# A change to a kernel

A Trainium2 kernel in Tile for eight cores. Each change is traced through the code before it is run; then its result is given, and at the end why.

## The inputs

From the reference program:

~~~python
D_MODEL = 1024
BATCH = 1
SEQ = 256
DEPTH = 2
HG_HEADS = 4
HG_DK = 128
HG_DV = 128
HG_WIDTH = HG_HEADS * HG_DV
HG_CHUNK = 64
DA_HEADS = 4
DA_HEAD_DIM = 64
DA_V_DIM = 2 * DA_HEAD_DIM
DA_WIDTH = DA_HEADS * DA_V_DIM
Q_BLOCK = 128
D_FF = 2816
N_EXPERTS = 8
TOP_K = 2
D_FF_EXPERT = 3584
N_DENSE = (DEPTH + 1) // 2
N_MOE = DEPTH // 2
ADA_CHUNKS = 6
EPS = 1e-6
IN_SIZES = (HG_HEADS * HG_DK, HG_HEADS * HG_DK, HG_WIDTH, HG_WIDTH,
            DA_HEADS * 2 * DA_HEAD_DIM, DA_HEADS * 2 * DA_HEAD_DIM, DA_WIDTH,
            D_MODEL, D_MODEL)
D_IN = sum(IN_SIZES)
kernel_name = "hybrid_hgrn2_diffattn_moe_adaln"
_drawn_inputs = setup_float32
def setup_float32(seed: int = 0) -> dict:
    key = jax.random.key(0)
    ks = jax.random.split(key, 24)
    f32 = jnp.float32
    D = D_MODEL
    def nrm(k, shape, scale):
        return jax.random.normal(k, shape, f32) * scale
    def gain(k, shape):
        return 1.0 + 0.05 * jax.random.normal(k, shape, f32)
    return {
        "x": nrm(ks[0], (BATCH, SEQ, D), 1.0),
        "c": nrm(ks[1], (BATCH, D), 1.0),
        "ada_w": nrm(ks[2], (DEPTH, D, ADA_CHUNKS * D), 0.5 * D ** -0.5),
        "ada_b": nrm(ks[3], (DEPTH, ADA_CHUNKS * D), 0.02),
        "norm_mix_g": gain(ks[4], (DEPTH, D)),
        "norm_ffn_g": gain(ks[5], (DEPTH, D)),
        "w_in": nrm(ks[6], (DEPTH, D, D_IN), D ** -0.5),
        "hgrn_lb_logits": nrm(ks[7], (DEPTH, HG_HEADS * HG_DK), 0.5),
        "hgrn_norm_g": gain(ks[8], (DEPTH, HG_DV)),
        "da_qnorm_g": gain(ks[9], (DEPTH, DA_HEAD_DIM)),
        "da_knorm_g": gain(ks[10], (DEPTH, DA_HEAD_DIM)),
        "da_lambda": nrm(ks[11], (DEPTH, 4, DA_HEAD_DIM), 0.1),
        "da_subln_g": gain(ks[12], (DEPTH, DA_V_DIM)),
        "w_branch_a": nrm(ks[13], (DEPTH, HG_WIDTH, D), HG_WIDTH ** -0.5),
        "w_branch_b": nrm(ks[14], (DEPTH, DA_WIDTH, D), DA_WIDTH ** -0.5),
        "w_out": nrm(ks[15], (DEPTH, D, D), D ** -0.5),
        "ffn_w1": nrm(ks[16], (N_DENSE, D, D_FF), D ** -0.5),
        "ffn_w3": nrm(ks[17], (N_DENSE, D, D_FF), D ** -0.5),
        "ffn_w2": nrm(ks[18], (N_DENSE, D_FF, D), D_FF ** -0.5),
        "moe_router": nrm(ks[19], (N_MOE, D, N_EXPERTS), D ** -0.5),
        "moe_w1": nrm(ks[20], (N_MOE, N_EXPERTS, D, D_FF_EXPERT), D ** -0.5),
        "moe_w3": nrm(ks[21], (N_MOE, N_EXPERTS, D, D_FF_EXPERT), D ** -0.5),
        "moe_w2": nrm(ks[22], (N_MOE, N_EXPERTS, D_FF_EXPERT, D), D_FF_EXPERT ** -0.5),
    }
def setup_float32(seed=0):
    import zlib
    import numpy as np
    out = dict(_drawn_inputs(seed))
    spreads = {}
    factors = {'hgrn_norm_g': 4.492,
     'da_qnorm_g': 5.262,
     'da_knorm_g': 4.406,
     'da_lambda': 2.669,
     'da_subln_g': 4.607}
    for name, (base, spread) in spreads.items():
        noise = np.random.default_rng([zlib.crc32(name.encode()), seed]).standard_normal(out[name].shape)
        drawn = base * np.exp(spread * noise) if base else spread * noise
        out[name] = __import__('jax').numpy.asarray(drawn.astype(out[name].dtype))
    for name, factor in factors.items():
        out[name] = (out[name] * factor).astype(out[name].dtype)
    return out
def setup_inputs():
    return {k: jnp.asarray(v).astype(jnp.bfloat16) for k, v in setup_float32(0).items()}
~~~

## The kernel

This version passes the check below. Parts that the changes do not touch are left out, as marked.

~~~python
import math
import numpy as np
import ml_dtypes
import concourse.bass as bass
from concourse import mybir
G8 = [list(range(8))]
BF = mybir.dt.bfloat16
FH = mybir.dt.float16
F32 = mybir.dt.float32
I32 = mybir.dt.int32
A = mybir.ActivationFunctionType
O = mybir.AluOpType
# ... lines 13 to 61 left out
def kernel(tc, ins, outs):
    nc = tc.nc
    V, S, P, T = nc.vector, nc.scalar, nc.gpsimd, nc.tensor
    out = outs[0]
    pid = nc.partition_id()
# ... lines 67 to 69 left out
    with tc.sbuf_pool(name="cst", bufs=1) as cst, \
# ... lines 71 to 73 left out
        def psum(dt=F32):
            return pp.tile([128, 512 if dt == F32 else 1024], dt, name="psb", tag="psb")
        def after(inst, marker):
            if marker is not None:
                tc.add_manual_dep(inst.ins, marker.ins.name, mybir.DependencyInfo(mybir.DependencyClass.Sync, mybir.DependencyReason.DATA),
                                  reason="weight stream pacing")
        acts, pend = [], []
        def order_only(inst, prev):
            tc.add_manual_dep(inst.ins, prev.ins.name, mybir.DependencyInfo(mybir.DependencyClass.NoSync, mybir.DependencyReason.SCHED_ONLY),
                              reason="activation table order")
        def act(*a, **kw):
            inst = S.activation(*a, **kw)
            for p in pend:
                order_only(inst, p)
            acts.append(inst)
            if len(acts) > 3:
                pend.clear()
            return inst
# ... lines 92 to 107 left out
        def kp(ap):
            return ap.rearrange("(k p) c -> p k c", p=128)
# ... lines 110 to 112 left out
        def piece(key, off, n, c, src, parts=128):
            pieces.append((key, off, n, c, src, parts))
        def add_ada(l):
            src = kp(ins["ada_w"][l])
            for h in range(2):
                piece(f"ada{l}{h}", 0, 4, 768, src[:, 4 * h:4 * h + 4])
        def add_win(l):
            src = kp(ins["w_in"][l])
            base = (pid % 4) * 128 + (pid // 4) * 2048
            for j in (1, 0, 2, 3):
                piece(f"wA{l}", 1024 * j, 8, 128, src[:, :, bass.ds(base + 512 * j, 128)])
            for j in range(2):
                piece(f"wB{l}", 1024 * j, 8, 128, src[:, :, bass.ds(pid * 128 + 3584 + 1024 * j, 128)])
        def add_out(l):
# ... lines 127 to 132 stand in the diff
        piece("f1", 0, 8, 352, kp(ins["ffn_w1"][0]))
        piece("f3", 0, 8, 352, kp(ins["ffn_w3"][0]))
# ... lines 135 to 146 stand in the diff
                piece(f"d{c}", 2048 * h, 2, 1024, kp(ins["moe_w2"][0, 0, r0:r0 + 256]))
        ptr = [0]
        def stream(n, marker=None):
            for _ in range(n):
                if ptr[0] >= len(pieces):
                    return
                key, off, k, c, src, parts = pieces[ptr[0]]
                if key not in ring_tiles and len(order) >= RING and order[len(order) - RING] not in consumed:
                    return
                ptr[0] += 1
                dst = view(key, k, c, off)
                if parts < 128:
                    dst = dst[0:parts]
                after(nc.sync.dma_start(out=dst, in_=src), marker)
# ... lines 161 to 166 left out
        nc.sync.dma_start(out=crow[:], in_=ins["c"][0].rearrange("(k p) -> k p", p=128))
        nc.scalar.dma_start(out=cB[:], in_=tb_b[:, :])
        stream(1)
        R_AB, R_NM, R_NF, R_HG, R_SL, R_LB, R_QN, R_KN, R_LV = 8, 20, 36, 52, 54, 56, 58, 60, 62
        nc.scalar.dma_start(out=rows[8:20, :], in_=ins["ada_b"].rearrange("l (j p) -> (l j) p", p=128))
        nc.scalar.dma_start(out=rows[20:36, :], in_=ins["norm_mix_g"].rearrange("l (j p) -> (l j) p", p=128))
        nc.scalar.dma_start(out=rows[36:52, :], in_=ins["norm_ffn_g"].rearrange("l (j p) -> (l j) p", p=128))
        stream(1)
        xes = tc.sbuf_pool(name="entry", bufs=1)
        xe = xes.__enter__()
        xt = xe.tile([128, 2, 1024], BF, name="xt")
# ... lines 178 to 197 stand in the diff
        iota1 = cB[:, 384:512]
        maskt = cB[:, 512:704].rearrange("p (l t) -> p l t", t=32)
# ... lines 200 to 202 left out
        ones = onest[:]
# ... lines 204 to 207 left out
        idh = cst.tile([128, 128], FH, name="idh")
        V.tensor_copy(idh[:], ident)
        cF = cst.tile([128, 128], F32, name="cF")
        P.tensor_copy(cF[:], ident)
        vec = cst.tile([128, 128], F32, name="vec")
        ps = psum(dt=BF)
        T.transpose(ps[:, 0:8], crow[:], ident[0:8, 0:8])
        tmp = cst.tile([128, 4, 8], F32, name="cst_tmp")
        V.tensor_copy(tmp[:, 3], ps[:, 0:8])
        act(tmp[:, 0], tmp[:, 3], A.Exp, scale=-1.0)
        V.tensor_scalar(tmp[:, 1], tmp[:, 0], 1e18, 1.0, O.min, O.add)
        V.reciprocal(tmp[:, 2], tmp[:, 1])
        cs = cst.tile([128, 8], FH, name="cs")
        V.tensor_tensor(cs[:], tmp[:, 3], tmp[:, 2], O.mult)
        ps = psum(dt=BF)
        T.transpose(ps[:, 0:128], rows[:], ident)
        V.tensor_copy(vec[:, 8:52], ps[:, 8:52])
        onehot = cst.tile([128, 8], F32, name="onehot")
        V.tensor_copy(onehot[:], cP[:, 0:8])
        agt = {}
        for n, sh, dt in (("ada0", [128, 8, 6], F32), ("ada1", [128, 8, 6], F32), ("o", [128, 8, 256], FH), ("y", [128, 8, 256], FH),
                          ("x", [128, 8, 154], F32), ("f", [128, 8, 256], BF)):
            agt[n] = wk.tile(sh, dt, name="ag_" + n)
        agv = {n: agt[n][:] for n in ("ada0", "ada1", "o", "y", "f")}
        agv["x"] = agt["x"][:, :, 0:130]
        agv["r"] = agt["x"][:]
        agv["m"] = agt["f"][:].rearrange("p r (t c) -> p r t c", t=2)
        agv["z"] = agt["o"][:].bitcast(BF).rearrange("p r f -> p (r f)").rearrange("p (t d) -> p t d", t=2)
        nsem = 13
        with tc.collective(replica_groups=G8, shared_outs=[t[:] for t in agt.values()], sems=nsem) as cc:
            sem_i = [0]
            def gather(name, src, repeat="R p f -> S p R f", rearrange=None, sizes=None):
                sem = cc.sems[sem_i[0]]
                sem_i[0] += 1
                dst = agv[name]
                if rearrange:
                    inc = cc.remote_dma_broadcast_einops(dst, src, remote_sem=sem, rearrange=rearrange)
                else:
# ... lines 246 to 252 stand in the diff
                        for k in range(4):
                            T.matmul(ps[:, 6 * h + j:6 * h + j + 1], view(f"ada{l}{h}", 4, 768)[:, k, 128 * j:128 * j + 128],
                                     cs[:, 4 * h + k:4 * h + k + 1], start=k == 0, stop=k == 3)
                done(f"ada{l}0", f"ada{l}1")
                mine = wk.tile([128, 6], F32, name="ada_m", tag=f"ada_m{l}")
                adb = wk.tile([128, 6], F32, name="ada_b", tag=f"ada_b{l}")
# ... lines 259 to 264 stand in the diff
                V.scalar_tensor_tensor(res[:, 1], fv[:, 4], 1.0, vec[:, R_NF + 8 * l:R_NF + 8 * l + 8], O.add, O.mult)
                shb = cst.tile([128, 2, 8], FH, name=f"shb{l}")
                V.tensor_copy(shb[:], fv[:, 0:4:3])
                own_t = cst.tile([128, 5, 8], F32, name=f"ownt{l}")
                oh = onehot[:].unsqueeze(1).broadcast_to([128, 2, 8])
                V.tensor_tensor(own_t[:, 0:2], res[:], oh, O.mult)
                V.tensor_tensor(own_t[:, 2:4], fv[:, 2:6:3], oh, O.mult)
                V.tensor_tensor(own_t[:, 4], fv[:, 3], onehot[:], O.mult)
# ... lines 273 to 279 stand in the diff
            for t in range(2):
                act(xsq[:], xt[:, t], A.Square, accum_out=st[:, t:t + 1])
            act(st[:, 2:4], st[:, 0:2], A.Ln, scale=1.0 / 1024, bias=epst[:])
            act(st[:, 2:4], st[:, 2:4], A.Exp, scale=-0.5)
# ... lines 284 to 305 stand in the diff
            lvv = vec[:, R_LV:R_LV + 8].rearrange("p (l b) -> p l b", b=2)
            lamp = cst.tile([128, 4], F32, name="lamp")
# ... lines 308 to 312 left out
            for i in range(2):
                T.matmul(ps[:, 0:4], ones, lampb[:, i], start=i == 0, stop=i == 1)
            lams = cst.tile([128, 4], F32, name="lams")
            act(lams[:], ps[:, 0:4], A.Exp)
            nlam = cst.tile([128, 2], F32, name="nlam")
            lam_init = [0.8 - 0.6 * math.exp(-0.3 * l) for l in range(2)]
            gq = cst.tile([128, 2], F32, name="gq")
            gsl = cst.tile([128, 2], F32, name="gsl")
            V.tensor_scalar(gq[:], vec[:, R_QN:R_QN + 2], 0.125, None, O.mult)
            for l in range(2):
                V.tensor_tensor(nlam[:, l:l + 1], lams[:, 2 * l + 1:2 * l + 2], lams[:, 2 * l:2 * l + 1], O.subtract)
                V.tensor_scalar(nlam[:, l:l + 1], nlam[:, l:l + 1], -lam_init[l], None, O.add)
                V.tensor_scalar(gsl[:, l:l + 1], vec[:, R_SL + l:R_SL + l + 1], 1.0 - lam_init[l], None, O.mult)
            lb = cst.tile([128, 4], F32, name="lb")
            V.tensor_tensor(lb[:, 0:1], vec[:, R_LB:R_LB + 1], vec[:, R_LB + 1:R_LB + 2], O.subtract)
            act(lb[:, 1:2], lb[:, 0:1], A.Exp)
            V.tensor_scalar(lb[:, 1:2], lb[:, 1:2], 1.0, None, O.add)
            V.reciprocal(lb[:, 2:3], lb[:, 1:2])
            V.tensor_scalar(lb[:, 3:4], lb[:, 2:3], -1.0, 1.0, O.mult, O.add)
            lnp = cst.tile([128, 1], F32, name="lnp")
            act(lnp[:], lb[:, 3:4], A.Ln)
            def rstd_from(dst, src, n):
                act(dst, src, A.Ln, scale=1.0 / n, bias=epst[:])
                return act(dst, dst, A.Exp, scale=-0.5)
            def bcast_rstd(full, tag):
                tot = wk.tile([128, 2], F32, name="tot", tag="tot" + tag)
                V.tensor_reduce(tot[:], full[:, :, 128:130].rearrange("p r t -> p t r"), X, O.add)
                rstd_from(tot[:], tot[:], 1024)
                rep = wk.tile([128, 2, 128], FH, name="rep", tag="rep")
                V.tensor_copy(rep[:], tot[:].unsqueeze(2).broadcast_to([128, 2, 128]))
                ps = psum()
                for t in range(2):
                    T.matmul(ps[:, 128 * t:128 * t + 128], rep[:, t], idh[:], start=True, stop=True)
                R = wk.tile([128, 256], F32, name="R", tag="R")
                act(R[:], ps[:, 0:256], A.Copy)
                return R
            def send_x(a_own):
                pay = wk.tile([128, 130], F32, name="pay", tag="pay")
                V.tensor_scalar(pay[:].bitcast(FH)[:, 0:256], xr[:], a_own, None, O.mult)
                sq = wk.tile([128, 256], BF, name="sqx", tag="sqx")
                act(sq[:], xr[:], A.Square)
                ps = psum()
                for t in range(2):
# ... lines 356 to 366 stand in the diff
            def mixer(l, hsrc, R, bias_sh):
# ... lines 368 to 375 stand in the diff
                if R is not None:
                    psb = psum()
                    for j in range(6):
                        for k in range(8):
# ... lines 380 to 385 stand in the diff
                    first = None
                    for k in range(8):
# ... lines 388 to 390 left out
                def block_ev(j, ps):
                    if R is None:
                        act(dst[j], ps[:, 0:256], A.Copy)
                    else:
                        t = wk.tile([128, 256], F32, name="evt", tag=f"evt{j % 2}")
                        V.tensor_tensor(t[:], ps[:, 0:256], R[:], O.mult)
                        act(dst[j], t[:], A.Identity, bias=bias[:, j:j + 1])
                mk = None
                for j in (1, 0, 2, 3):
                    ps, m = block_mm(j)
                    block_ev(j, ps)
                    mk = mk or m
                done(f"wA{l}")
# ... lines 404 to 410 stand in the diff
                with cmp.Else():
# ... lines 412 to 421 stand in the diff
                mk = None
                for k in range(4):
                    m = T.matmul(psA[:, 0:256], wpa[:, k], oall[:, k], start=k == 0, stop=k == 3)
                    mk = mk or m
                psB = psum()
                for k in range(4, 8):
                    T.matmul(psB[:, 0:256], wpa[:, k], oall[:, k], start=k == 4, stop=k == 7)
                ya = wk.tile([128, 2, 256], F32, name="ya", tag="ya")
                V.tensor_tensor(ya[:, 0], psA[:, 0:256], sg[:, 0], O.mult)
# ... lines 431 to 438 stand in the diff
                    m = T.matmul(ps[:, 0:256], wo[:, k], yall[:, k], start=k == 0, stop=k == 7)
# ... lines 440 to 446 stand in the diff
                ps = psum()
                T.matmul(ps[:, 0:256], lhsT, sq[:], start=True, stop=True)
                rs = wk.tile([128, 256], F32, name="hrs", tag="hrs" + tag)
                rstd_from(rs[:], ps[:, 0:256], n)
                V.scalar_tensor_tensor(dst, o, gain, rs[:], O.mult, O.mult)
                return ps
            def hg_body(l, pj, qk, vb, op, wk):
                z, g = pj[:, 0], pj[:, 1]
                a = wk.tile([128, 4, 256], F32, name="hga")
                na, e, ln, ls = a[:, 0], a[:, 1], a[:, 2], a[:, 3]
                V.scalar_tensor_tensor(na, z, -1.0, z, O.mult, O.min)
                act(e, na, A.Exp)
                act(ln, e, A.Ln, bias=1.0)
# ... lines 460 to 463 left out
                act(f[:], ls, A.Exp)
                if l == 0:
                    V.tensor_tensor_scan(b2[:, 1], onesf[:], ls, 0.0, O.mult, O.add)
                    V.tensor_tensor(kd[:], ls, z, O.subtract)
                    act(qk[:, 0], kd[:], A.Exp)
                else:
                    V.tensor_tensor(kd[:], ls, z, O.subtract)
                    V.tensor_scalar(f[:], f[:], lb[:, 3:4], lb[:, 2:3], O.mult, O.add)
                    V.tensor_scalar(f[:], f[:], 1e-18, None, O.max)
                    act(ls, f[:], A.Ln)
                    act(qk[:, 0], kd[:], A.Exp, bias=lnp[:])
                    V.tensor_tensor_scan(b2[:, 1], onesf[:], ls, 0.0, O.mult, O.add)
                V.tensor_scalar(b2[:, 0], b2[:, 1], -1.0, None, O.mult)
                D = wk.tile([128, 7, 256], F32, name="hgD")
                F = wk.tile([128, 7, 256], FH, name="hgF")
                Wl = wk.tile([128, 8, 256], FH, name="hgW")
                def halves(tile, h, mid):
                    n = 128 // h
                    if mid:
                        return bass.AP(tile[:].tensor, h - 1, [[512, 128], [2 * h, n], [256, 2], [0, h]])
                    return bass.AP(tile[:].tensor, 0, [[512, 128], [2 * h, n], [256 + h, 2], [1, h]])
                def lv(t, i, h):
                    return t[:, i].rearrange("p (n a b) -> p n a b", a=2, b=h)
                hs = [B // 2 for B in LV]
                for i in range(7):
# ... lines 489 to 495 stand in the diff
                STt = wk.tile([128, 384], FH, name="hgST")
                P.memset(STt[:], 0.0)
                psv = psum(dt=FH)
                for t in range(2):
                    T.transpose(psv[:, 128 * t:128 * t + 128], vb[:, 128 * t:128 * t + 128], idh[:])
                vt = wk.tile([128, 2, 128], FH, name="vt_h")
                V.tensor_copy(vt[:], psv[:, 0:256].rearrange("p (t c) -> p t c", t=2))
                psS = psum()
                T.matmul(psS[:, 0:128], Wl[:, 0, 0:128], Wl[:, 0, 128:256], start=True, stop=True)
                act(STt[:, 128:256], psS[:, 0:128], A.Copy)
                for t in range(2):
                    o0 = 128 * t
                    T.matmul(psS[0:64, 128 + 64 * t:192 + 64 * t], Wl[:, 1, o0:o0 + 64], Wl[:, 1, o0 + 64:o0 + 128], start=True, stop=True)
                for t in range(2):
                    for hh in range(2):
                        o0 = 128 * t + 64 * hh
                        T.matmul(psS[64 * hh:64 * hh + 32, 256 + 32 * t:288 + 32 * t], Wl[:, 2, o0:o0 + 32], Wl[:, 2, o0 + 32:o0 + 64], start=True, stop=True)
                Sv = STt[:].rearrange("p (a c) -> p a c", a=3)[:, 0:3:2]
                act(Sv[0:64, :, 64:128], psS[0:64, 128:256].rearrange("p (a c) -> p a c", a=2), A.Copy)
                for hh in range(2):
                    act(Sv[64 * hh:64 * hh + 32, :, 64 * hh + 32:64 * hh + 64],
                        psS[64 * hh:64 * hh + 32, 256:320].rearrange("p (a c) -> p a c", a=2), A.Copy)
                psG = psum()
                Gv = psG[:, 0:384].rearrange("p (l t c) -> p l t c", l=6, t=2)
                for i in (5, 0, 1, 2, 3, 4):
                    for j in range(8):
                        pr = slice(32 * (j % 4), 32 * (j % 4) + 32)
                        cr = slice(32 * j, 32 * j + 32)
                        if i == 5:
                            lh, rh = qk[:, 0, cr], qk[:, 1, cr]
                        elif i == 4:
                            lh, rh = qk[:, 0, cr], Wl[:, 7, cr]
# ... lines 528 to 532 left out
                Gr = wk.tile([128, 2, 32], FH, name="hgGr")
                with nc.allow_low_precision(reason="the masks are disjoint: one term of each sum is not zero"):
                    V.tensor_reduce(Gr[:], Gm[:].rearrange("p l t c -> p t c l"), X, O.add)
                Sd = wk.tile([128, 2, 128], FH, name="hgSd")
# ... lines 537 to 543 stand in the diff
                T.matmul(pso[:, 128:256], vt[:, 1], STt[:, 256:384], start=False, stop=False)
                for t in range(2):
                    T.matmul(pso[:, 128 * t:128 * t + 128], vt[:, t], Sd[:, t], start=False, stop=t == 1)
                sq = wk.tile([128, 256], BF, name="hsqh")
                act(sq[:], pso[:, 0:256], A.Square)
                og = wk.tile([128, 256], F32, name="og_h")
                V.scalar_tensor_tensor(og[:], pso[:, 0:256], vec[:, R_HG + l:R_HG + l + 1], gs[:], O.mult, O.mult)
                ps = psS
                T.matmul(ps[:, 0:256], ones, sq[:], start=True, stop=True)
                rs = wk.tile([128, 256], F32, name="hrsh")
                rstd_from(rs[:], ps[:, 0:256], 128)
                V.tensor_tensor(op[:], og[:], rs[:], O.mult)
            def da_body(l, pj, qk, vb, op, wk):
                qn = wk.tile([128, 256], FH, name="qn")
                kn = wk.tile([128, 256], FH, name="kn")
                psk = head_norm(wk, pj[:, 0], 64, bones, vec[:, R_KN + l:R_KN + l + 1], kn[:], "k")
                psq = head_norm(wk, qk[:, 1], 64, bones, gq[:, l:l + 1], qn[:], "q")
                psv = psum(dt=FH)
                for t in range(2):
                    T.transpose(psv[:, 128 * t:128 * t + 128], vb[:, 128 * t:128 * t + 128], idh[:])
                vt = wk.tile([128, 2, 128], FH, name="vt_d")
                V.tensor_copy(vt[:], psv[:, 0:256].rearrange("p (t c) -> p t c", t=2))
                sc = wk.tile([128, 2, 384], F32, name="sc")
                mx = wk.tile([128, 4], F32, name="mx")
                lsum = wk.tile([128, 4], F32, name="lsum")
                pe = wk.tile([128, 2, 384], F32, name="pexp")
                for c in range(2):
                    pr = slice(64 * c, 64 * c + 64)
                    ps = psum()
                    T.matmul(ps[:, 0:128], qn[pr, 0:128], kn[pr, 0:128], start=True, stop=True)
                    T.matmul(ps[:, 128:384], qn[pr, 128:256], kn[pr, :], start=True, stop=True)
                    V.tensor_tensor(sc[:, c], ps[:, 0:384], abias, O.add)
                    for i in range(2):
                        cr = slice(128 * i, 128 + 256 * i)
                        V.tensor_reduce(mx[:, 2 * c + i:2 * c + i + 1], sc[:, c, cr], X, O.max, negate=True)
                        act(pe[:, c, cr], sc[:, c, cr], A.Exp, bias=mx[:, 2 * c + i:2 * c + i + 1],
# ... lines 580 to 583 left out
                w = wk.tile([128, 384], FH, name="wda")
                for i in range(2):
                    cr = slice(128 * i, 128 + 256 * i)
                    V.tensor_scalar(pe[:, 1, cr], pe[:, 1, cr], rl[:, 2 + i:3 + i], None, O.mult)
                    V.scalar_tensor_tensor(w[:, cr], pe[:, 0, cr], rl[:, i:i + 1], pe[:, 1, cr], O.mult, O.add)
                psw = psum(dt=FH)
                for i in range(3):
                    T.transpose(psw[:, 128 * i:128 * i + 128], w[:, 128 * i:128 * i + 128], idh[:])
                wT = wk.tile([128, 384], FH, name="wT")
                V.tensor_copy(wT[:], psw[:, 0:384])
                pso = psk
                T.matmul(pso[:, 0:256], vt[:, 0], wT[:, 0:256], start=True, stop=False)
                T.matmul(pso[:, 128:256], vt[:, 1], wT[:, 256:384], start=False, stop=True)
                sq = wk.tile([128, 256], BF, name="hsqo")
                act(sq[:], pso[:, 0:256], A.Square)
                ps = psq
                T.matmul(ps[:, 0:256], ones, sq[:], start=True, stop=True)
                og = wk.tile([128, 256], F32, name="og_d")
                V.tensor_scalar(og[:], pso[:, 0:256], gsl[:, l:l + 1], None, O.mult)
                rs = wk.tile([128, 256], F32, name="hrso")
# ... lines 604 to 617 stand in the diff
                return view(("f1", "f3")[i], 8, 352)
            psb = psum()
            for i in range(2):
                for j in range(3):
                    for k in range(8):
                        T.matmul(psb[0:cw[j], 3 * i + j:3 * i + j + 1], fw(i)[:, k, 128 * j:128 * j + cw[j]], AD0["shb"][:, 1, k:k + 1],
# ... lines 624 to 628 left out
            with tc.sbuf_pool(name="ffp", bufs=1, reuse_waits="tile") as wf:
                table(SET_SILU)
                hid = wf.tile([128, 3, 256], BF, name="hid")
                mk = None
                for j in range(3):
                    c = cw[j]
                    tt = wf.tile([128, 2, 256], F32, name="ftt", tag=f"ftt{j}")
                    for i in range(2):
                        ps = psum()
                        for k in range(8):
                            m = T.matmul(ps[0:c, 0:256], fw(i)[:, k, 128 * j:128 * j + c], xa[:, k, 0:256], start=k == 0, stop=k == 7)
                            mk = mk or m
                        V.tensor_tensor(tt[0:c, i], ps[0:c, 0:256], Rf[0:c], O.mult)
                    act(tt[0:c, 0], tt[0:c, 0], A.Silu, bias=fb[0:c, j:j + 1])
# ... lines 643 to 649 stand in the diff
                    ps = psum()
# ... lines 651 to 654 left out
                        V.tensor_copy(fo[:, d], ps[:, 0:256])
# ... lines 656 to 680 stand in the diff
            sq = wk.tile([128, 256], BF, name="sqx", tag="sqx")
            act(sq[:], xr[:], A.Square)
            shr = wk.tile([128, 128], FH, name="shr")
            V.tensor_copy(shr[:], AD1["own"][:, 4:5].broadcast_to([128, 128]))
            pst = psum(dt=FH)
            for t in range(2):
                T.transpose(pst[:, 128 * t:128 * t + 128], xa2[:, 128 * t:128 * t + 128], idh[:])
            psl = psum()
            T.matmul(psl[:, 18:26], shr[:], rt[:], start=True, stop=True)
            for t in range(2):
                T.matmul(psl[:, 9 * t:9 * t + 8], xa2[:, 128 * t:128 * t + 128], rt[:], start=True, stop=True)
                T.matmul(psl[:, 9 * t + 8:9 * t + 9], sq[:, 128 * t:128 * t + 128], ones[:, 0:1], start=True, stop=True)
# ... lines 693 to 698 stand in the diff
                V.tensor_reduce(red[:], rf[:, :, 128:154].rearrange("p r c -> p c r"), X, O.add)
# ... lines 700 to 703 left out
                for t in range(2):
                    V.scalar_tensor_tensor(lg[:, t], rv[:, t, 0:8], rstd[:, t:t + 1], red[:, 18:26], O.mult, O.add)
# ... lines 706 to 711 left out
                V.tensor_reduce(rr[:, :, 0], owl[:], X, O.add)
# ... lines 713 to 717 left out
                T.matmul(psp[:, 1:2], ones, msk[:, 0:1], start=False, stop=True)
                T.matmul(psp[:, 2:3], ones, msk[:, 0:1], start=True, stop=False)
                T.matmul(psp[:, 2:3], ones, msk[:, 1:2], start=False, stop=True)
                pm = wm.tile([128, 4], F32, name="pm")
                V.scalar_tensor_tensor(pm[:, 0:2], psp[:, 0:2], 1.0, msk[:], O.add, O.mult)
                V.tensor_scalar(pm[:, 2:4], pm[:, 0:2], -128.0, None, O.add)
                cnt = wm.tile([128, 1], I32, name="cnt")
                V.tensor_copy(cnt[:], psp[:, 2:3])
                Psel = wm.tile([128, 2, 128], FH, name="Psel")
                for t in range(2):
                    V.tensor_scalar(Psel[:, t], iota1, pm[:, t:t + 1], rstd[:, t:t + 1], O.is_equal, O.mult)
                V.tensor_tensor(rr[:, :, 0], rr[:, :, 0], m8[:, :, 0], O.subtract)
                V.tensor_tensor(rr[:, :, 2], m8[:, :, 1], m8[:, :, 0], O.subtract)
                act(rr[:, :, 0:3:2], rr[:, :, 0:3:2], A.Exp)
                V.tensor_scalar(rr[:, :, 2], rr[:, :, 2], 1.0, None, O.add)
# ... lines 733 to 735 left out
                hE = wm.tile([128, 8, 128], FH, name="hE")
                def select(dst, P_):
                    mk = None
                    for h in range(2):
                        ps = psum()
                        for k in range(4):
                            for t in range(2):
                                m = T.matmul(ps[:, 128 * k:128 * k + 128], rx[:, 4 * h + k, 128 * t:128 * t + 128], P_[:, t], start=t == 0, stop=t == 1)
                                mk = mk or m
# ... lines 745 to 752 stand in the diff
                        V.tensor_scalar(Pc[:, t], iota1, pm[:, off + t:off + t + 1], rr[:, t, 3:4], O.is_equal, O.mult)
                    psc = psum(dt=BF)
                    for t in range(2):
                        T.transpose(psc[:, 128 * t:128 * t + 128], Pc[:, t], ident)
# ... lines 757 to 761 left out
                for c in range(7):
                    wg, wu = view(f"g{c}", 8, 512), view(f"u{c}", 8, 512)
                    pg, pu = psum(), psum()
                    for (p_, w_) in ((pg, wg), (pu, wu)):
                        for j in range(4):
                            for k in range(8):
                                T.matmul(p_[:, 128 * j:128 * j + 128], w_[:, k, 128 * j:128 * j + 128], hE[:, k], start=k == 0, stop=k == 7)
# ... lines 769 to 772 left out
                    stream(200)
# ... lines 774 to 776 left out
                with tc.If(nrt > 128):
                    overflow(tc, nc, ins, wm, psum, pm, rstd, rr, iota1, select, ptrans, yov)
# ... lines 779 to 817 left out
    V, S, T = nc.vector, nc.scalar, nc.tensor
# ... lines 819 to 851 left out
~~~

## The check

Each version is built for the chip and then run in the instruction-level simulator with its race detector on. The run must end, and the outputs must be finite and agree with the reference within bounds. A version can fail by a data race, a semaphore race, a deadlock, NaN or inf, wrong values, a read of memory that it has not written, or a refusal by the build. The simulator fills memory that was never written with NaN and refuses most reads of bytes that still belong to an earlier tile. Tile gives a tile its slot at its first write; tiles of one tag take their slots in the order in which the code first writes them, while other ready work may be reordered; a deadlock over slots is found when the kernel is built.

## Change 1, to the kernel above

~~~diff
--- before.py
+++ after.py
@@ -127,6 +127,10 @@
             piece(f"wB{l}", 2048, 4, 128, kp(ins["w_branch_a"][l]))
             piece(f"wB{l}", 2560, 4, 128, kp(ins["w_branch_b"][l]))
             piece(f"wB{l}", 3072, 8, 128, ins["w_out"][l].rearrange("(p k) c -> p k c", k=8))
+        def add_gu(c):
+            for nm, w in (("g", "moe_w1"), ("u", "moe_w3")):
+                for h in range(2):
+                    piece(f"{nm}{c}", 2048 * h, 4, 512, kp(ins[w][0, 0])[:, 4 * h:4 * h + 4, 512 * c:512 * c + 512])
         add_ada(0)
         add_win(0)
         add_out(0)
@@ -135,12 +139,12 @@
         piece("f2", 0, 2, 1024, kp(ins["ffn_w2"][0, 0:256]))
         piece("f2", 2048, 1, 1024, ins["ffn_w2"][0, 256:352].unsqueeze(1), 96)
         add_ada(1)
+        add_gu(0)
+        add_gu(1)
         add_win(1)
         add_out(1)
-        for c in range(7):
-            for nm, w in (("g", "moe_w1"), ("u", "moe_w3")):
-                for h in range(2):
-                    piece(f"{nm}{c}", 2048 * h, 4, 512, kp(ins[w][0, 0])[:, 4 * h:4 * h + 4, 512 * c:512 * c + 512])
+        for c in range(2, 7):
+            add_gu(c)
         for c in range(7):
             for h in range(2):
                 r0 = 512 * c + 256 * h
@@ -178,20 +182,18 @@
         nc.sync.dma_start(out=xt[:], in_=ins["x"][0].rearrange("(t p) d -> p t d", p=128))
         xo = xe.tile([128, 2, 128], BF, name="xo")
         nc.scalar.dma_start(out=cP[:], in_=tb_p[bass.ds(pid, 1)].rearrange("o p c -> (o p) c"))
-        stream(4)
         rows2 = cst.tile([128, 128], BF, name="rows2")
         P.memset(rows2[:], 0.0)
-        nc.scalar.dma_start(out=rows2[52:54, :], in_=ins["hgrn_norm_g"][:, :])
-        nc.scalar.dma_start(out=rows2[54:56, :], in_=ins["da_subln_g"][:, :])
-        nc.scalar.dma_start(out=rows2[56:58, :], in_=ins["hgrn_lb_logits"][:, :])
+        nc.gpsimd.dma_start(out=rows2[52:54, :], in_=ins["hgrn_norm_g"][:, :])
+        nc.gpsimd.dma_start(out=rows2[54:56, :], in_=ins["da_subln_g"][:, :])
+        nc.gpsimd.dma_start(out=rows2[56:58, :], in_=ins["hgrn_lb_logits"][:, :])
         for R_, nm in ((R_QN, "da_qnorm_g"), (R_KN, "da_knorm_g")):
-            nc.scalar.dma_start(out=rows2[R_:R_ + 2, :].rearrange("l (h d) -> l h d", h=2),
+            nc.gpsimd.dma_start(out=rows2[R_:R_ + 2, :].rearrange("l (h d) -> l h d", h=2),
                                 in_=ins[nm][:, :].unsqueeze(1).broadcast_to([2, 2, 64]))
-        nc.scalar.dma_start(out=rows2[62:70, 0:64], in_=ins["da_lambda"].rearrange("l a d -> (l a) d"))
+        nc.gpsimd.dma_start(out=rows2[62:70, 0:64], in_=ins["da_lambda"].rearrange("l a d -> (l a) d"))
         rt = cst.tile([128, 8], BF, name="rt")
-        nc.scalar.dma_start(out=rt[:], in_=ins["moe_router"][0])
-        stream(2)
-        nc.sync.dma_start(out=xo[:], in_=ins["x"][0].rearrange("(t p) d -> p t d", p=128)[:, :, bass.ds(pid * 128, 128)])
+        nc.gpsimd.dma_start(out=rt[:], in_=ins["moe_router"][0])
+        stream(1)
         ident = cB[:, 0:128]
         bones = cB[:, 128:256]
         triu = cB[:, 256:384]
@@ -246,7 +248,7 @@
                     inc = cc.remote_dma_broadcast_einops(dst, src, remote_sem=sem, repeat=repeat, sizes=sizes)
                 cc.wait_inc(sem, inc, acquire=[dst])
                 return dst
-            def ada_layer(l):
+            def ada_layer(l, hook=None):
                 ps = psum()
                 for h in range(2):
                     for j in range(6):
@@ -259,6 +261,7 @@
                 V.tensor_tensor(adb[:], ps[:, 0:6], vec[:, R_AB + 6 * l:R_AB + 6 * l + 6], O.add)
                 V.tensor_tensor(mine[:], ps[:, 6:12], adb[:], O.add)
                 full = gather(f"ada{l}", mine[:])
+                hook and hook(cc.last_trigger)
                 fv = full.rearrange("p r j -> p (r j)").rearrange("p (c k) -> p c k", k=8)
                 res = cst.tile([128, 2, 8], F32, name=f"adaA{l}")
                 V.scalar_tensor_tensor(res[:, 0], fv[:, 1], 1.0, vec[:, R_NM + 8 * l:R_NM + 8 * l + 8], O.add, O.mult)
@@ -273,7 +276,11 @@
                 own = cst.tile([128, 5], F32, name=f"own{l}")
                 V.tensor_reduce(own[:], own_t[:], X, O.add)
                 return dict(fv=fv, a=res, shb=shb, own=own)
-            AD0 = ada_layer(0)
+            def start_rest(trig):
+                stream(3, trig)
+                after(nc.sync.dma_start(out=xo[:], in_=ins["x"][0].rearrange("(t p) d -> p t d", p=128)[:, :, bass.ds(pid * 128, 128)]), trig)
+                stream(17, trig)
+            AD0 = ada_layer(0, start_rest)
             AD = {0: AD0}
             xsq = xe.tile([128, 1024], BF, name="xsq")
             st = xe.tile([128, 4], F32, name="st")
@@ -284,22 +291,22 @@
             xn = xe.tile([128, 2, 1024], FH, name="xn")
             for t in range(2):
                 V.tensor_scalar(xn[:, t], xt[:, t], st[:, 2 + t:3 + t], None, O.mult)
-            xr = wk.tile([128, 256], F32, name="xr")
+            hT = xe.tile([128, 8, 256], FH, name="hT")
+            pts = [psum(dt=FH) for _ in range(2)]
+            for k in range(8):
+                for t in range(2):
+                    T.transpose(pts[k // 4][:, 256 * (k % 4) + 128 * t:256 * (k % 4) + 128 * t + 128], xn[:, t, 128 * k:128 * k + 128], idh[:])
             ps = psum(dt=BF)
             for t in range(2):
                 T.transpose(ps[:, 128 * t:128 * t + 128], xo[:, t], ident)
+            for k in (0, 4, 1, 5, 2, 6, 3, 7):
+                pv = pts[k // 4][:, 256 * (k % 4):256 * (k % 4) + 256]
+                if k >= 4:
+                    act(hT[:, k], pv, A.Identity, scale=AD0["a"][:, 0, k:k + 1], bias=AD0["fv"][:, 0, k:k + 1])
+                else:
+                    V.tensor_scalar(hT[:, k], pv, AD0["a"][:, 0, k:k + 1], AD0["fv"][:, 0, k:k + 1], O.mult, O.add)
+            xr = wk.tile([128, 256], F32, name="xr")
             V.tensor_copy(xr[:], ps[:, 0:256])
-            hT = xe.tile([128, 8, 256], FH, name="hT")
-            for k in range(8):
-                if k % 4 == 0:
-                    ps = psum(dt=FH)
-                pv = ps[:].rearrange("p (k t) -> p k t", k=4)
-                for t in range(2):
-                    T.transpose(pv[:, k % 4, 128 * t:128 * t + 128], xn[:, t, 128 * k:128 * k + 128], idh[:])
-                if k % 2:
-                    act(hT[:, k], pv[:, k % 4], A.Identity, scale=AD0["a"][:, 0, k:k + 1], bias=AD0["fv"][:, 0, k:k + 1])
-                else:
-                    V.tensor_scalar(hT[:, k], pv[:, k % 4], AD0["a"][:, 0, k:k + 1], AD0["fv"][:, 0, k:k + 1], O.mult, O.add)
             ps = psum(dt=BF)
             T.transpose(ps[:, 0:128], rows2[:], ident)
             V.tensor_copy(vec[:, 52:128], ps[:, 52:128])
@@ -356,11 +363,8 @@
                     T.matmul(ps[:, t:t + 1], sq[:, 128 * t:128 * t + 128], ones[:, 0:1], start=True, stop=True)
                 V.tensor_copy(pay[:, 128:130], ps[:, 0:2])
                 return gather("x", pay[:])
-            def sigmoid(dst, x, bias=None):
-                if bias is None:
-                    act(dst, x, A.Exp, scale=-1.0)
-                else:
-                    act(dst, x, A.Exp, scale=-1.0, bias=bias)
+            def sigmoid(dst, x, prev):
+                order_only(act(dst, x, A.Exp, scale=-1.0), prev)
                 V.tensor_scalar(dst, dst, 1e18, 1.0, O.min, O.add)
                 act(dst, dst, A.Ln)
                 act(dst, dst, A.Exp, scale=-1.0)
@@ -368,8 +372,7 @@
                 pj = wk.tile([128, 2, 256], F32, name="pj", tag="pj")
                 qk = wk.tile([128, 2, 256], FH, name="qk", tag="qk")
                 vb = wk.tile([128, 256], FH, name="vb", tag="vb")
-                gt = wk.tile([128, 2, 256], F32, name="gt", tag="gt")
-                dst = [qk[:, 1], pj[:, 0], vb[:], pj[:, 1], gt[:, 0], gt[:, 1]]
+                dst = [qk[:, 1], pj[:, 0], vb[:], pj[:, 1]]
                 bias = None
                 def wcol(j):
                     return view(f"wA{l}", 8, 128, 1024 * j) if j < 4 else view(f"wB{l}", 8, 128, 1024 * (j - 4))
@@ -380,6 +383,8 @@
                             T.matmul(psb[:, j:j + 1], wcol(j)[:, k], bias_sh[:, k:k + 1], start=k == 0, stop=k == 7)
                     bias = wk.tile([128, 6], F32, name="pbias")
                     V.tensor_copy(bias[:], psb[:, 0:6])
+                    nbias = wk.tile([128, 6], F32, name="pnbias")
+                    V.tensor_scalar(nbias[:], bias[:], -1.0, None, O.mult)
                     R = R()
                 def block_mm(j):
                     ps = psum()
@@ -404,7 +409,6 @@
                 ps4 = block_mm(4)[0]
                 ps5 = block_mm(5)[0]
                 op = wk.tile([128, 256], FH, name="op", tag="op")
-                yield mk
                 with tc.If(pid < 4) as cmp:
                     with tc.sbuf_pool(name=f"hgp{l}", bufs=1, reuse_waits="tile") as ph:
                         hg_body(l, pj, qk, vb, op, ph)
@@ -412,10 +416,19 @@
                     with tc.sbuf_pool(name=f"dap{l}", bufs=1, reuse_waits="tile") as ph:
                         da_body(l, pj, qk, vb, op, ph)
                 oall = gather("o", op[:])
-                block_ev(4, ps4)
-                block_ev(5, ps5)
+                trig = cc.last_trigger
+                yield trig
                 sg = wk.tile([128, 2, 256], F32, name="sg", tag="sg")
-                sigmoid(sg[:], gt[:])
+                for i, p_ in enumerate((ps4, ps5)):
+                    if R is None:
+                        m = act(sg[:, i], p_[:, 0:256], A.Exp, scale=-1.0)
+                    else:
+                        m = V.tensor_tensor(sg[:, i], p_[:, 0:256], R[:], O.mult)
+                        act(sg[:, i], sg[:, i], A.Exp, scale=-1.0, bias=nbias[:, 4 + i:5 + i])
+                    after(m, trig)
+                V.tensor_scalar(sg[:], sg[:], 1e18, 1.0, O.min, O.add)
+                act(sg[:], sg[:], A.Ln)
+                act(sg[:], sg[:], A.Exp, scale=-1.0)
                 wpa = view(f"wB{l}", 8, 128, 2048)
                 wo = view(f"wB{l}", 8, 128, 3072)
                 psA = psum()
@@ -431,8 +444,8 @@
                 V.tensor_tensor(ya[:, 1], psB[:, 0:256], sg[:, 1], O.mult)
                 yb = wk.tile([128, 256], FH, name="yb", tag="yb")
                 V.tensor_tensor(yb[:], ya[:, 0], ya[:, 1], O.add)
-                yield mk
                 yall = gather("y", yb[:], repeat="R (a b) f -> S (R a) b f", sizes={"b": 8})
+                yield cc.last_trigger
                 ps = psum()
                 mk = None
                 for k in range(8):
@@ -440,7 +453,7 @@
                     mk = mk or m
                 done(f"wB{l}")
                 V.scalar_tensor_tensor(xr[:], ps[:, 0:256], AD[l]["own"][:, 2:3], xr[:], O.mult, O.add)
-                yield mk
+                yield None
             def head_norm(wk, o, n, lhsT, gain, dst, tag):
                 sq = wk.tile([128, 256], BF, name="hsq", tag="hsq" + tag)
                 act(sq[:], o, A.Square)
@@ -489,7 +502,7 @@
                     (P if i >= 5 else V).tensor_tensor(lv(D, i, hs[i]), halves(b2, hs[i], False), halves(b2, hs[i], True), O.subtract)
                     if i in (0, 2, 4, 6):
                         i0 = max(i - 1, 0)
-                        act(F[:, i0:i + 1], D[:, i0:i + 1], A.Exp)
+                        lastF = act(F[:, i0:i + 1], D[:, i0:i + 1], A.Exp)
                         for m in range(i0, i + 1):
                             V.tensor_tensor(lv(Wl, m, hs[m]), lv(F, m, hs[m]), halves(qk, hs[m], False), O.mult)
                 P.tensor_tensor(Wl[:, 7], f[:], qk[:, 1], O.mult)
@@ -537,7 +550,7 @@
                 V.tensor_tensor(Sd[:].rearrange("p t (j c) -> p t j c", c=32), Gr[:].unsqueeze(2).broadcast_to([128, 2, 4, 32]),
                                 cB[:, 704:708].unsqueeze(1).unsqueeze(3).broadcast_to([128, 2, 4, 32]), O.mult)
                 gs = wk.tile([128, 256], F32, name="gs_h")
-                sigmoid(gs[:], g)
+                sigmoid(gs[:], g, lastF)
                 P.tensor_tensor(gs[:], gs[:], g, O.mult)
                 pso = psum()
                 T.matmul(pso[:, 0:256], vt[:, 0], STt[:, 0:256], start=True, stop=False)
@@ -604,14 +617,13 @@
                 rstd_from(rs[:], ps[:, 0:256], 128)
                 V.tensor_tensor(op[:], og[:], rs[:], O.mult)
             mx0 = mixer(0, hT, None, None)
-            mk = next(mx0)
-            stream(9, mk)
-            mk = next(mx0)
+            stream(2, next(mx0))
+            stream(2, next(mx0))
+            AD[1] = AD1 = ada_layer(1)
+            next(mx0)
             xes.__exit__(None, None, None)
-            stream(1, mk)
-            mk = next(mx0)
-            stream(1, mk)
             xa32 = send_x(AD0["own"][:, 1:2])
+            stream(6, cc.last_trigger)
             xa = agt["x"][:].bitcast(FH)
             cw = [128, 128, 96]
             def fw(i):
@@ -643,7 +655,6 @@
                     V.scalar_tensor_tensor(hid[0:c, j], tt[0:c, 1], fb[0:c, 3 + j:4 + j], tt[0:c, 0], O.add, O.mult)
                 table(SET_LN)
                 done("f1", "f3")
-                stream(5, mk)
                 fo = wf.tile([128, 8, 256], BF, name="fo")
                 f2 = view("f2", 3, 1024)
                 for d in range(8):
@@ -656,25 +667,20 @@
                     else:
                         act(fo[:, d], ps[:, 0:256], A.Copy)
                 done("f2")
-                AD1 = ada_layer(1)
-                AD[1] = AD1
                 fr = gather("f", fo[:], rearrange="R p S f -> S p R f")
+                stream(4, cc.last_trigger)
             ps = psum()
             mk = None
             for r in range(8):
                 m = T.matmul(ps[:, 0:256], ident, fr[:, r], start=r == 0, stop=r == 7)
                 mk = mk or m
             V.scalar_tensor_tensor(xr[:], ps[:, 0:256], AD0["own"][:, 3:4], xr[:], O.mult, O.add)
-            stream(4, mk)
             xa32 = send_x(AD1["own"][:, 0:1])
-            xa = agt["x"][:].bitcast(FH)
+            stream(15, cc.last_trigger)
             mx1 = mixer(1, xa, lambda: bcast_rstd(xa32, "m"), AD1["shb"][:, 0])
-            mk = next(mx1)
-            stream(9, mk)
-            mk = next(mx1)
-            stream(1, mk)
-            mk = next(mx1)
-            stream(1, mk)
+            stream(2, next(mx1))
+            stream(2, next(mx1))
+            next(mx1)
             pay = wk.tile([128, 154], F32, name="payr")
             xa2 = wk.tile([128, 256], FH, name="xa2")
             V.tensor_scalar(xa2[:], xr[:], AD1["own"][:, 1:2], None, O.mult)
@@ -693,6 +699,7 @@
             act(pay[:].bitcast(FH)[:, 0:256], pst[:, 0:256], A.Copy)
             V.tensor_copy(pay[:, 128:154], psl[:, 0:26])
             rf = gather("r", pay[:])
+            stream(200, cc.last_trigger)
             rx = rf.bitcast(FH)
             with tc.sbuf_pool(name="moe", bufs=1, reuse_waits="tile") as wm:
                 red = wm.tile([128, 26], F32, name="red")
@@ -745,8 +752,7 @@
                         V.tensor_tensor(dst[:, 4 * h:4 * h + 4], ps[:].rearrange("p (k c) -> p k c", k=4),
                                         AD1["fv"][:, 3, 4 * h:4 * h + 4].unsqueeze(2).broadcast_to([128, 4, 128]), O.add)
                     return mk
-                mk = select(hE, Psel)
-                stream(200, mk)
+                select(hE, Psel)
                 def ptrans(off):
                     Pc = wm.tile([128, 2, 128], BF, name="Pc", tag="Pc")
                     for t in range(2):
~~~

### Trace

1. Hunks, in order.
 - `add_gu(c)`: emits the g/u pieces; g0,u0,g1,u1 now stand before `add_win(1)`, c=2..6 after `add_out(1)`. Touches ring order.
 - Start: `stream(4)`, `stream(2)` become one `stream(1)`; rows2 and rt loads move to the gpsimd queue; the xo load is removed here.
 - `ada_layer(l, hook)`: hook called with `cc.last_trigger`; `start_rest` issues 3 pieces, xo, 17 pieces.
 - hT: two PSUM tiles `pts`, one for xo, evictions regrouped; xr later.
 - `sigmoid(dst, x, prev)`; gt dropped; nbias added; sg computed straight from ps4/ps5; yields moved.
 - hg_body: `lastF`.
 - Driver: `ada_layer(1)` moves between the y gather and its use; stream counts and markers change; the second `xa` binding is dropped; `stream(200)` moves to after the r gather.

2. Piece numbering. ada0 1-2, wA0 3-6, wB0 7-11 (two from win, three from out), f1 12, f3 13, f2 14-15, ada1 16-17, g0 18-19, u0 20-21, g1 22-23, u1 24-25, wA1 26-29, wB1 30-34, g2..u6 35-54, d0..d6 55-68. Stream totals: 1, 2, 3, then the hook 6 and 23. After the o gather 25, after y 27, after x 33, after f 37, after the second x up to 52.

3. Is every weight loaded before its reader? The layer 0 mixer reads pieces 3-11, the FFN 12-15, `ada_layer(1)` 16-17: all at or below 23, provided the ring does not stop the hook. `RING` is in a left-out line. The gate is `order[len(order) - RING] not in consumed`. ada11 is key nine, so with eight keys present it looks at order[8-RING]. At the hook, `done(f"ada{l}0", f"ada{l}1")` has already run, because it precedes the gather; so entries 0 and 1 are consumed and any RING of 7 or more admits piece 17. RING is not printed; the rest is checked over values from 7 up.

4. Can wA1/wB1 starve behind the early g and u tiles? Keys in order: ada00, ada01, wA0, wB0, f1, f3, f2, ada10, ada11, g0, u0, g1, u1, wA1, wB1, g2...
 With RING 12: u1 (13th) needs order[0], wA1 order[1], wB1 order[2]=wA0, all consumed by then; g2 needs wB0, u2 f1, g3 f3, u3 f2, g4 ada10, u4 ada11; g5 needs g0, so the stream halts at piece 46 with a plain return.
 With RING 8: u1 needs f1, so the stream stalls at 23 until `done("f1", "f3")`; the call `stream(4)` after f takes it to 27 and `stream(15)` carries it through 34, before mixer 1. wA1 needs f3 and wB1 needs f2, both done. At 7, wA1 needs f2 and wB1 ada10, also done.
 So mixer 1 finds its weights.

5. Does the ring stall for good? With RING 12 it halts at g5 because g0 is unread. mixer 1's `stream(2)` calls may return empty. The MoE loop then reads c=0 and calls `stream(200)` every trip; its first trip needs only g0,u0, and the last c=6. The `done` line of that loop is left out, but the loop order g0,u0,g1.. equals the new key order apart from wA1/wB1, consumed earlier. A returned stream emits no blocked DMA. Every emitted DMA waits only for readers traced before it, so no sync-queue cycle appears.

6. Could the marker make a cycle? `after(..., trig)` makes an SP DMA, or the first sg instruction, wait for a trigger. The hook's trigger needs `mine`, which needs ada0 (pieces 1-2, issued unmarked), rows, crow. Those do not stand behind the marked DMAs. xo is marked and read only by the later `T.transpose(... xo[:, t] ...)`. The o trigger needs op, from either arm; the sg instruction waiting on it is traced after it. No backward edge. `cc.last_trigger` itself is library behaviour not printed; nothing printed contradicts it, and the hook passes it as an object with `.ins`, or None, which `after` skips.

7. Name order. `start_rest` uses xo, pid, stream, after: all bound by then. `AD[1] = AD1 = ada_layer(1)` runs before mx1 needs `AD[l]["own"]`. `xa` stays the view `agt["x"][:].bitcast(FH)`, same bytes as the removed line. `mk` in the FFN is unused now; `select` still returns it. `sigmoid` has one remaining visible caller, with lastF, set at i=0,2,4,6 and hence bound; both instructions are ACT ones in the same If arm, and the edge is NoSync forward.

8. Yields: three per mixer: after o, after y, after xr update. The driver calls next three times for each, so xr is updated before `send_x` and before xa2. hT's last reads are block_mm(5), before the first yield; xes exits after the third. The removed waits were pacing markers only; data waits are Tile's.

9. Gathers. ada1 moves from before f to after y. Each takes the next `cc.sems` entry, on all cores in the same order, and the count is unchanged. ada1 has its own buffer, so an early arrival overwrites nothing. Did the old ada1 gather hold back a remote overwrite? The second x write follows receipt of f from all cores, and f follows each core's reads of the first x through hid and fo. The o write of layer 1 follows x. The chain stands without ada1.

10. PSUM. pts[0], pts[1], ps: three banks; ps4/ps5 do not exist yet there. Each FH tile is 1024 x 2 B = one 2 KiB bank; k=7,t=1 writes 896..1023, in range. Transposes are unit-step with even runs, so the pairing rule for 2-byte transposes that the Trainium skill's PSUM page gives is kept. DVE reads pts[0] for k<4, ACT pts[1] for k>=4: different banks, so the collision its PSUM page warns of cannot arise there, and Tile orders PE against them. xr's copy still uses `ps`, which the regrouped loop does not rebind.

11. sg. Without R: exp(-ps4) from PSUM to fp32 SBUF. With R: ps*R on VectorE (one PSUM input, one SBUF), then exp(-t - bias) with nbias = -bias. Then min 1e18, +1, Ln, Exp(-): 1/(1+exp(-v)), the same value as before, with the clamp still in place. nbias is written before `R = R()` and only in the branch that reads it. ps4 and ps5 were held across the If before too; SBUF loses gt (2 KiB) and gains a 24-byte row.

12. gpsimd loads: rows2 is memset on Pool, then written by Pool-queue DMAs, bf16 to bf16, no transpose, so the software path is legal; a wait orders memset and DMA under Tile. The read is the later transpose into vec[:,52:128], before gq, lb and nlam use it. rt is read far later.

13. Weighing. The riskiest new access is the reading of ada1, wA1 and wB1 out of a reordered ring; the gate plus `done` before the hook closes it for any RING from 7 up. What remains is the unseen `RING` and `cc.last_trigger`. No printed line leads to a race, an unloaded read or a changed value, so a pass is forecast.

Verdict before the run: it passes the check (chance of passing: 80 in 100).

### Result

The version deadlocked.

~~~text
concourse.bass_interp.DeadlockException: Deadlock detected!
Tile psb_452 (needed by I-411, BassTileConditionalBlock from kernel.py::412) is waiting for a slot of tag 'psb' (without tag= or offset=, a tile's tag is its name) of pool 'ps' (bufs=8); only 2 of that tag's slots are held (by psb_392, psb_401), but this control-flow block can't start until as many are free as its body uses.
If the tiles on a line above must be live at the same time, raise bufs= for their tag or give some of them another tag.
Core 0, ins I-617, InstRemoteDMABroadcastHostgenTriggerAnt from kernel.py::248 deadlocked waiting for instruction I-543, InstTensorTensor from kernel.py::568 to complete in instruction I-617
Core 0, ins I-617, InstRemoteDMABroadcastHostgenTriggerAnt from kernel.py::248 deadlocked waiting for instruction I-615, InstTensorTensor from kernel.py::618 to complete in instruction I-617
Core 0, ins I-618, InstRemoteWaitInc from kernel.py::249 deadlocked waiting for instruction I-617, InstRemoteDMABroadcastHostgenTriggerAnt from kernel.py::248 to complete in instruction I-618
Core 0, ins I-620, InstDMACopy from kernel.py::164 deadlocked waiting for instruction I-617, InstRemoteDMABroadcastHostgenTriggerAnt from kernel.py::248 to complete in instruction I-620
Core 0, ins I-621, InstDMACopy from kernel.py::164 deadlocked waiting for instruction I-617, InstRemoteDMABroadcastHostgenTriggerAnt from kernel.py::248 to complete in instruction I-621
Core 0, ins I-623, InstActivation from kernel.py::85 deadlocked waiting for instruction I-617, InstRemoteDMABroadcastHostgenTriggerAnt from kernel.py::248 to complete in instruction I-623
Core 0, ins I-624, InstActivation from kernel.py::85 deadlocked waiting for instruction I-617, InstRemoteDMABroadcastHostgenTriggerAnt from kernel.py::248 to complete in instruction I-624
Core 0, ins I-625, InstTensorScalarPtr from kernel.py::429 deadlocked waiting for instruction I-624, InstActivation from kernel.py::85 to complete in instruction I-625
[cut]
~~~

## Trying a fix

The If block I-411 wants psb_452, a tile of its body, and cannot start with two of the 8 psb slots held. Those two, psb_392 and psb_401, are likely ps4 and ps5, the last PSUM tiles written before the If. Their readers, likely I-623 and I-624, wait for trigger I-617, which waits for I-543 and I-615, the op writes of both arms inside that block. The cycle is set off by `after(m, trig)`. Before the change, `block_ev(4, ps4)` and `block_ev(5, ps5)` stood after the If in the code but had no dependence on it, so Tile could run them first. A repair can free both banks without the trigger. Gating the SBUF-only clamp instead keeps the pacing, and the shared mixer mends both layers. The message is cut.

~~~diff
--- before.py
+++ after.py
@@ -426,6 +426,5 @@
                         m = V.tensor_tensor(sg[:, i], p_[:, 0:256], R[:], O.mult)
                         act(sg[:, i], sg[:, i], A.Exp, scale=-1.0, bias=nbias[:, 4 + i:5 + i])
-                    after(m, trig)
-                V.tensor_scalar(sg[:], sg[:], 1e18, 1.0, O.min, O.add)
+                after(V.tensor_scalar(sg[:], sg[:], 1e18, 1.0, O.min, O.add), trig)
                 act(sg[:], sg[:], A.Ln)
                 act(sg[:], sg[:], A.Exp, scale=-1.0)
~~~

The two evictions now depend only on ps4, ps5 and, in layer 1, R and nbias, so they can run before the If and return both slots. The clamp still waits for the trigger but holds only sg in SBUF. The values do not change and no tile is added. The risk is a second fault that the build deadlock hid, in the reordered ring, the ada1 gather or the left-out lines; that is weighed as moderate. Chance of passing: 82 in 100.

The patched version passed the check.

The run confirms the cause: with the trigger edge moved from the two readers to the clamp, the check passes. It does not give the exact number of slots that the block needs: by the message more than 6, and by the pass at most the 8 of the pool. Nor does it show the behavior on a chip, where the patched version was not run. The patch cures the fault and adds no order beyond the change's own. It gives up holding the two reads of `ps4` and `ps5` behind the trigger, and in layer 1 also the `A.Exp` after each; the clamp, `A.Ln` and last `A.Exp` still wait.

## Why change 1 failed

The deciding rule comes from the message: the block cannot start until as many slots are free as its body uses. Of 8, 6 were free, and that was not enough. `hg_body` calls `psum()` 4 times in the printed lines. `da_body` takes 6: `head_norm` twice, `psv`, `ps` twice, `psw`. How the block counts the two arms is not printed. Before the change, early evictions into `gt` could free the other two slots.

On a chip. The build stops while the instructions are being ordered, so no program exists and nothing reaches a chip.

The trace in hindsight. Step 11 said "ps4 and ps5 were held across the If before too". That assumed text order; the old evictions stood after the gather but depended on nothing in the block, and Tile may reorder ready work.

Step 6 asked whether the marker could make a cycle and closed with "traced after it. No backward edge". It left out slots, and a slot is an edge too: the release of `ps4` waited on the trigger, and the block that comes before the trigger needed slots.

Step 10 counted banks for `pts`, and no step counted `psum()` in the arms. Beside two pinned tiles out of 8 slots, the 6 printed calls of the larger arm would have left no spare. The sum of both arms, 10, is more than the pool's 8 slots, and the patched version passes with 8, so the block's need is at most 8. A margin of zero at best should have lowered the confidence in step 13, which named only `RING` and `cc.last_trigger` as open. The ring recount in steps 2 to 4 holds.

To carry over. When a new dependency makes the reader of a tile written before a Tile `If` wait for work that depends on that block, treat the tile's slot as held through the whole block, and compare the remaining slots of its tag with what the body uses. The number of allocation calls in the arms is a warning, not the exact need. A tile whose reader merely stands later in the text is not pinned in that way.
